# A change to a kernel

A Trainium2 kernel in raw Bass. Each change is traced through the code before it is run; then its result is given, and at the end why.

## The inputs

From the reference program:

~~~python
D_MODEL = 1024
BATCH = 1
SEQ = 1024
DEPTH = 2
GRID_W = 64
CTX_LEN = 256
ROPE_BASE = 10000.0
A_HEADS = 4
A_DQK = D_MODEL // (8 * A_HEADS)
A_DV = 2 * A_DQK
A_WIDTH = A_HEADS * A_DV
A_QK = A_HEADS * 2 * A_DQK
Q_BLOCK = 128
B_HEADS = 4
B_DK = D_MODEL // (4 * B_HEADS)
B_DV = D_MODEL // (4 * B_HEADS)
B_WIDTH = B_HEADS * B_DV
B_QK = B_HEADS * B_DK
RET_CHUNK = 128
RET_LOG_GAMMA = tuple(math.log(1.0 - 2.0 ** (-5 - h)) for h in range(B_HEADS))
C_GROUPS = 4
C_WIDTH = D_MODEL // 4
C_GW = C_WIDTH // C_GROUPS
POOL_WINDOWS = (2, 4, 8, 16)
D_WIDTH = D_MODEL // 4
CONV_K = 31
MIX_WIDTH = A_WIDTH + B_WIDTH + C_WIDTH + D_WIDTH
D_FF = ((8 * D_MODEL + 3 * 256 - 1) // (3 * 256)) * 256
COL_SIZES = (A_QK, A_WIDTH, B_QK, B_WIDTH, A_QK, B_QK, B_WIDTH, B_WIDTH, C_WIDTH, 2 * D_WIDTH)
CTX_COLS = A_QK + A_WIDTH + B_QK + B_WIDTH
IN_COLS = sum(COL_SIZES)
kernel_name = 'hybrid_diffusion_parallel_groups'
_drawn_inputs = setup_inputs
def setup_inputs(seed: int = 0) -> dict:
    key = jax.random.key(seed)
    ks = jax.random.split(key, 28)
    L, D = DEPTH, D_MODEL
    def nrm(k, shape, s):
        return jax.random.normal(k, shape, jnp.float32) * s
    def gain(k, shape):
        return 1.0 + 0.1 * jax.random.normal(k, shape, jnp.float32)
    return {
        'x': nrm(ks[0], (BATCH, SEQ, D), 1.0),
        'c': nrm(ks[1], (BATCH, D), 1.0),
        'ctx': nrm(ks[2], (BATCH, CTX_LEN, D), 1.0),
        'c_ctx': nrm(ks[3], (D,), 1.0),
        'w_ada': nrm(ks[4], (L, D, 6 * D), 0.5 * D ** -0.5),
        'b_ada': nrm(ks[5], (L, 6 * D), 0.02),
        'g_pre_mix': gain(ks[6], (L, D)),
        'g_post_mix': gain(ks[7], (L, D)),
        'g_pre_ffn': gain(ks[8], (L, D)),
        'g_post_ffn': gain(ks[9], (L, D)),
        'w_in': nrm(ks[10], (L, D, IN_COLS), D ** -0.5),
        'w_out': nrm(ks[11], (L, MIX_WIDTH, D), MIX_WIDTH ** -0.5),
        'lam_q1': nrm(ks[12], (L, A_DQK), 0.1),
        'lam_k1': nrm(ks[13], (L, A_DQK), 0.1),
        'lam_q2': nrm(ks[14], (L, A_DQK), 0.1),
        'lam_k2': nrm(ks[15], (L, A_DQK), 0.1),
        'g_subln': gain(ks[16], (L, A_DV)),
        'w_pool': nrm(ks[17], (L, C_GROUPS, C_GW, C_GW), C_GW ** -0.5),
        's_pool': 0.5 + 0.1 * jax.random.normal(ks[18], (L, C_WIDTH), jnp.float32),
        'conv_w': nrm(ks[19], (L, CONV_K, 1, D_WIDTH), CONV_K ** -0.5),
        'conv_b': nrm(ks[20], (L, D_WIDTH), 0.02),
        'conv_ln_g': gain(ks[21], (L, D_WIDTH)),
        'conv_ln_b': nrm(ks[22], (L, D_WIDTH), 0.02),
        'w_conv_out': nrm(ks[23], (L, D_WIDTH, D_WIDTH), D_WIDTH ** -0.5),
        'w_ffn_gate': nrm(ks[24], (L, D, D_FF), D ** -0.5),
        'w_ffn_up': nrm(ks[25], (L, D, D_FF), D ** -0.5),
        'w_ffn_down': nrm(ks[26], (L, D_FF, D), D_FF ** -0.5),
    }
def setup_inputs(seed=0):
    import zlib
    import numpy as np
    out = dict(_drawn_inputs(seed))
    spreads = {}
    factors = {'lam_q1': 26.857,
     'lam_k1': 5.361,
     'lam_q2': 8.0,
     'lam_k2': 200.0,
     'conv_b': 8.0,
     'conv_ln_g': 2.724,
     'conv_ln_b': 35.899,
     'g_subln': 3.816,
     's_pool': 3.522}
    for name, (base, spread) in spreads.items():
        noise = np.random.default_rng([zlib.crc32(name.encode()), seed]).standard_normal(out[name].shape)
        drawn = base * np.exp(spread * noise) if base else spread * noise
        out[name] = jnp.asarray(drawn.astype(out[name].dtype))
    for name, factor in factors.items():
        out[name] = (out[name] * factor).astype(out[name].dtype)
    return out
~~~

## The kernel

This version passes the check below. Parts that the changes do not touch are left out, as marked.

~~~python
import math
from contextlib import ExitStack
import numpy as np
import concourse.bass as bass
from concourse import mybir
ALU = mybir.AluOpType
ACT = mybir.ActivationFunctionType
AX = mybir.AxisListType
F32 = mybir.dt.float32
F16 = mybir.dt.float16
P = 128
D = 1024
KD = D // P
LAYERS = 2
CTX, LAT = 256, 1024
TOK = CTX + LAT
NTILE = TOK // P
# ... lines 18 to 25 left out
PADW = HALF + CTX + HALF + LAT + HALF
SEG = ((HALF, 0, CTX), (2 * HALF + CTX, CTX, LAT))
WS, XS = 64.0, 16.0
UNS = 1.0 / (WS * XS)
H, U, G, Y = 0, 8, 16, 24
CD_UNITS, B_UNITS, A_UNITS = 6, 10, 6
# ... lines 32 to 43 left out
def spans(t0):
    return [(a, min(a + 512, TOK)) for a in range(t0, TOK, 512)]
class Chain:
    def __init__(self, eng, s):
        self.eng, self.s, self.base, self.k = eng, s, 0, 0
    def link(self, ins):
        ins.then_inc(self.s, 1)
        self.k += 1
        self.eng.wait_ge(self.s, self.base + self.k)
    def enter(self, r, per):
        self.outer = self.base + self.k
        self.base, self.k = self.outer + r * per, 0
    def leave(self, n, per):
        assert self.k == per, (self.k, per)
        self.base, self.k = self.outer + n * per, 0
def build(nc, a, out):
    with ExitStack() as ctx:
        def sb(name, shape, dt=F32):
            return ctx.enter_context(nc.sbuf_tensor(name, shape, dt))
        def sem(name):
            return ctx.enter_context(nc.semaphore(name))
        R = sb("R", [P, 32, TOK])
        X = sb("X", [P, 4 * PADW])
        stage = sb("stage", [P, 2, KD, P])
        whi = sb("whi", [P, 2, KD, P], F16)
        wlo = sb("wlo", [P, 2, KD, P], F16)
        ident = sb("ident", [P, P])
        ones = sb("ones", [P, P])
        perm = sb("perm", [P, P])
        SW = sb("SW", [P, 768])
        T = sb("T", [P, 1024])
        small = sb("small", [P, LAYERS, SM_W])
# ... lines 76 to 81 stand in the diff
        nhalf = tiny[:, 0:1]
        epsv = tiny[:, 1:3]
        smax = tiny[:, 4:8].rearrange("p (b c) -> p b c", b=2)
        nbias = tiny[:, 8:12].rearrange("p (b c) -> p b c", b=2)
        den = tiny[:, 12:16].rearrange("p (b c) -> p b c", b=2)
        beta = tiny[:, 24:26]
        st8 = sb("st8", [P, 4, 8])
        rl, rinv = st8[:, 3, 0:4], st8[:, 3, 4:8]
        PS = ctx.enter_context(nc.psum_tensor("PS", [P, 8, 512], F32))
        R16 = R[:, :, :].rearrange("p r t -> p (r t)").bitcast(F16).rearrange("p (r t) -> p r t", r=32)
        PSF = PS[:, :, :].rearrange("p b t -> p (b t)")
        def hl(row, part, c0, c1):
            return R16[:, row, part * TOK + c0:part * TOK + c1]
        def hlr(row, n, part, c0, w):
            return R16[:, row:row + n, bass.ds(part * TOK + c0, w)]
        def slot(s, t0=0):
            return PSF[:, 1536 * s:1536 * s + TOK - t0]
# ... lines 99 to 101 left out
        def vv(l, kind, norm, stream, d):
            return vec[:, l, kind, norm, stream, d:d + 1]
        def xrow(i):
            return X[:, i * PADW:i * PADW + TOK]
# ... lines 106 to 132 left out
        PER_LAYER = dict(
# ... lines 134 to 136 left out
            states_zero=1, tr_ps=NTILE, v_tok=NTILE, k_tok=NTILE, vw=NTILE, kv_ps=NTILE, state=NTILE - 1, kv_fwd=NTILE - 1,
            state_fwd=NTILE - 1,
            sc_ps=NTILE, masked=NTILE, y_ps=NTILE, y_mid=NTILE, y_sq=NTILE, y_var=NTILE, y_pow=NTILE, y_norm=NTILE,
            yt_ps=NTILE, yb_sum=NTILE, yb_hi=NTILE, yb_done=NTILE,
            a_tab=64, perm_ps=12, rot=12, rot_hi=12, rot_lo=12, stk_ps=48, stk_act=24, stk_dve=24,
# ... lines 142 to 148 stand in the diff
        ffn_ring_landed = [sem(f"ffn_ring_landed{j}") for j in range(2)]
        ring_landed = [sem(f"ring_landed{j}") for j in range(3)]
        for l in range(LAYERS):
            for run in (("c", "l") if l < LAYERS - 1 else ("l",)):
                for n in "scores nbias exps w wt_ps wt_hi wt_lo pv o_sum o_var o_pow o_norm ot_ps ot_hi ot_done".split():
                    S[f"{n}_{run}{l}"] = sem(f"{n}_{run}_{l}")
        X16 = X[:, :].bitcast(F16)
# ... lines 156 to 167 left out
        def unit0(l, stage, part=0):
# ... lines 169 to 187 left out
        def row_lat(l, after_mix=True):
            return CTX if l == LAYERS - 1 else 0
        block = ctx.enter_context(nc.Block())
        B_ORDER = [1, 0] + list(range(NTILE - 1, CT - 1, -1))
        def fwd_products(i):
            return sum(t < NTILE - 1 for t in B_ORDER[:i + 1])
        def first_tok(l):
# ... lines 195 to 200 stand in the diff
            runs = [("l", CT, NTILE - CT, NTILE)]
            return runs if first_tok(l) else [("c", 0, CT, CT)] + runs
        def key_groups(nk):
            return [(g, min(4, nk - g)) for g in range(0, nk, 4)]
        def turned(p, w):
            return PS[:, 6, 0:w] if p < 2 else PSF[:, 1536 + TOK:1536 + TOK + w]
# ... lines 207 to 222 left out
        def pairs(eng, n, body, start=0):
            for i in range(2 * start):
                body(i, i, 0)
            if n > 2 * start + 2:
                with eng.Fori(start, n // 2 - 1) as r:
                    for j in range(2):
                        body(2 * r + j, j, r)
            for j in range(2):
                body(n - 2 + j, j, n // 2 - 1)
        @block.sync
        def _(sp):
            sp.dma_start(small[:, :, :], a["small"]).then_inc(S["smalls"], 16)
            sp.dma_start(csil[:, :, :], a["c2"]).then_inc(S["smalls"], 16)
# ... lines 236 to 248 stand in the diff
                             a["w_ada"][bass.ds(i + ADA_F0, 1)].rearrange("a p k m -> p (a k) m")
                             ).then_inc(ffn_ring_landed[j], 16)
            def stream(u0, n, K, src, then=None):
                start = 0
                if u0 == 0:
                    for j in range(2):
                        sp.dma_start(stage[:, j, 0:K, :], src[j]).then_inc(w_landed[j], 16)
# ... lines 256 to 258 left out
                with sp.Fori(start, n // 2) as r:
                    for j in range(2):
                        sp.wait_ge(S["w_lo"], 2 * r + (u0 + j - 1))
# ... lines 262 to 265 left out
            for l in range(LAYERS):
# ... lines 267 to 269 left out
                else:
                    sp.wait_ge(S["h_rows"], 2 * KD * l)
                    sp.wait_ge(S["stk_ps"], at("stk_ps", l-1) + 4 * 2 * (len(spans(0)) + len(spans(first_tok(l - 1)))))
                for j in range(2):
                    sp.dma_start(R[:, Y + j, :], a["cnt"][j]).then_inc(S["cd_tab"], 16)
# ... lines 275 to 279 left out
                for j in range(2):
                    sp.dma_start(xrow(2 + j), a["ropeB"][j]).then_inc(S["b_tab"], 16)
                sp.wait_ge(S["tr_ps"], at("tr_ps", l) + NTILE)
                sp.dma_start(RB[:, 0:1024], a["dmask"]).then_inc(S["d_tab"], 16)
                sp.wait_ge(S["yb_done"], at("yb_done", l) + NTILE - first_tok(l) // P)
                for j in range(2):
                    sp.dma_start(xrow(2 + j), a["ropeA"][j]).then_inc(S["a_tab"], 16)
# ... lines 287 to 291 left out
                sp.wait_ge(S["vec_ready"], 2 * l + 1)
# ... lines 293 to 303 left out
                for q, nf in enumerate(FPARTS):
                    gu, down = a["w_gu"][l][2 * f0:2 * (f0 + nf)], a[f"w_down{q}"][l]
                    if l or q:
                        stream(unit0(l, "gu", q), 2 * nf, KD, gu)
# ... lines 308 to 314 stand in the diff
                            modulation(j, j)
                        stream(unit0(l, "gu", q) + 2, 2 * nf - 2, KD, gu[2:2 * nf], lambda r, j: modulation(2 * r + (2 + j), j))
                        stream(unit0(l, "down", q), KD, nf, down, lambda r, j: modulation(2 * r + (2 * nf + j), j))
                    f0 += nf
            for d in range(KD):
                sp.wait_ge(S["h_rows"], 2 * KD * LAYERS - KD + d + 1)
                sp.dma_start(out[d], R[:, H + d, CTX:TOK]).then_inc(S["out_done"], 16)
            sp.wait_ge(S["out_done"], 16 * KD)
# ... lines 323 to 355 stand in the diff
                NG, keys = len(groups), nk * P
                def scores(r, h, c):
                    n = 4 * r + h
                    if not (isinstance(r, int) and n == 0):
                        pe.wait_ge(s("exps"), 2 * n + (c - 1))
                    if c and NG == 3 and not (isinstance(r, int) and n < 2):
# ... lines 362 to 367 left out
                def turn(r, h, p):
# ... lines 369 to 372 left out
                    if p == 2:
                        pe.wait_ge(s("exps"), 2 * n + 4 if not (isinstance(r, int) and n == 4 * nt - 1) else 2 * n + 2)
# ... lines 375 to 447 left out
            for i in range(ADA_FIRST):
                pe.wait_ge(ada_landed[i % 8], 32)
                for k in range(KD):
                    last = mm(PSF[:, 3072 + 2 * i:3074 + 2 * i], R[:, G + i, k * P:(k + 1) * P],
                              csil[:, k, :], start=(k == 0), stop=(k == KD - 1))
                last.then_inc(S["ada_used"], 1)
            pe.wait_ge(S["consts"], 32)
            for l in range(LAYERS):
# ... lines 456 to 464 stand in the diff
                pe.wait_ge(S["pooled"], at("pooled", l) + 2)
                for j in range(2):
                    for c, (c0, c1) in enumerate(sp0):
# ... lines 468 to 470 left out
                        mm(PS[:, 6 + n % 2, 0:c1 - c0], wpool[:, j, :], R[:, Y + 2 + j, c0:c1],
# ... lines 472 to 474 left out
                pe.wait_ge(S["slot_free"], u0 + 16)
# ... lines 476 to 516 left out
                def products(i):
                    pe.wait_ge(S["vw"], at("vw", l) + i + 1)
                    pe.wait_ge(S["k_tok"], at("k_tok", l) + i + 1)
                    if i >= 2:
                        pe.wait_ge(S["state"], at("state", l) + i - 1)
                        pe.wait_ge(S["kv_fwd"], at("kv_fwd", l) + fwd_products(i - 2))
                    for dr, vw in enumerate((T[:, 512:1024], vw_fwd)):
                        for q in range(2):
                            if (i < NTILE - 1, B_ORDER[i] < NTILE - 1)[dr]:
                                last = mm(PS[:, KV_BANKS[dr][i % 2], q * P:(q + 1) * P],
                                          T[:, (i % 2) * 256 + q * P:(i % 2) * 256 + (q + 1) * P],
                                          vw[:, (i % 2) * 256 + q * P:(i % 2) * 256 + (q + 1) * P], start=True, stop=True)
                    last.then_inc(S["kv_ps"], 1)
# ... lines 530 to 583 left out
                for u in range(A_UNITS):
                    gemm_unit(u0 + 16 + u, u % 2, KD, U, 0 if u < 2 or u >= 4 else t0)
                    for m, (i, c0, c1) in enumerate(rotary(l)):
                        if i == u - 1:
                            pe.wait_ge(S["slot_free"], u0 + 16 + u)
# ... lines 589 to 593 left out
                for n, (m, i, j, c0, c1) in enumerate(stacks(l)):
                    w = c1 - c0
                    pe.wait_ge(S["rot_lo"], at("rot_lo", l) + m + 1)
                    if n == 2:
                        pe.wait_ge(S["slot_free"], u0 + NIN)
# ... lines 599 to 614 left out
                pe.wait_ge(S["vt_done"], at("vt_done", l) + NTILE)
                for run, t_first, nt, nk in attend_runs(l):
                    attend(l, run, t_first, nt, nk)
                    pe.wait_ge(S[f"ot_done_{run}{l}"], nt)
# ... lines 619 to 638 stand in the diff
            A = nc.scalar.activation
            own = Chain(act, S["act_own"])
            def hi_part(v, j, K):
                act.wait_ge(w_landed[j], 8 * v + (16 - 8 * j))
                if not (isinstance(v, int) and v < 2):
                    act.wait_ge(S["units"], v - 1)
                A(whi[:, j, 0:K, :], stage[:, j, 0:K, :], ACT.Copy, scale=WS).then_inc(S["w_hi"], 1)
            def units(u0, n, evac):
                def body(i, j, r):
                    nxt = u0 + i + 1
                    if isinstance(i, int):
                        if nxt < len(UK):
                            hi_part(nxt, 1 - j, UK[nxt])
                    else:
                        hi_part(nxt, 1 - j, UK[u0 + 1])
# ... lines 654 to 677 stand in the diff
                NG, keys = len(groups), nk * P
                def exps(r, h, c):
                    n = 4 * r + h
                    act.wait_ge(s("nbias"), 2 * n + (c + 1))
                    if not (isinstance(r, int) and n < 2):
                        act.wait_ge(s("w"), n - 1)
                    A((P1, P2)[c][h % 2][:, 0:keys], slot(c)[:, 0:keys], ACT.Exp, scale=SCORE,
                      bias=nbias[:, h % 2, c:c + 1], accum_out=den[:, h % 2, c:c + 1]).then_inc(s("exps"), 1)
                def wt_hi(r, h, p):
# ... lines 687 to 692 left out
                    A(WTb(h, p)[:, 0, 0:w], turned(p, w), ACT.Copy).then_inc(s("wt_hi"), 1)
                def out_hi(r):
                    act.wait_ge(s("ot_ps"), r + 1)
                    A(hlr(Y, 2, 0, (t_first + r) * P, P), PS[:, 6, 0:256].rearrange("p (j t) -> p j t", j=2),
                      ACT.Copy, scale=sm(l, "g_sub")).then_inc(s("ot_hi"), 1)
# ... lines 698 to 717 left out
            A(T[:, 768:784], csil[:, :, :].rearrange("p k s -> p (k s)"), ACT.Tanh, scale=0.5).then_inc(S["c_tanh"], 1)
            act.wait_ge(S["lam_dots"], 1)
            A(lamv[:, 4:8], lamv[:, 0:4], ACT.Exp).then_inc(S["lam_exp"], 1)
            act.wait_ge(S["h_in"], 16 * KD)
            for d in range(KD):
                if d >= 2:
# ... lines 724 to 737 stand in the diff
                        last = A(dst[:, p0:p0 + n], slot(j, t0)[:, c0 - t0:c0 - t0 + n], kind,
                                 scale=UNS if r == 0 else UNS * 0.5)
                    last.then_inc(S["slot_free"], 1)
                for r in range(CD_UNITS // 2):
                    for j in range(2):
                        u = u0 + 2 * r + j
                        hi_part(u + 1, 1 - j, KD)
                        act.wait_ge(S["units"], u + 1)
# ... lines 746 to 748 left out
                units(u0 + 6, 4, lambda i, j, r: A(R[:, bass.ds(G + i, 1), :], slot(j), ACT.Copy,
                                                   scale=UNS).then_inc(S["slot_free"], 1))
                units(u0 + 10, 2, lambda i, j, r: A(R[:, G + 4 + i, t0:], slot(j, t0), ACT.Copy,
                                                    scale=UNS).then_inc(S["slot_free"], 1))
                units(u0 + 12, 4, lambda i, j, r: A(R[:, bass.ds(G + 6 + i, 1), t0:], slot(j, t0), ACT.Tanh,
                                                    scale=UNS * 0.5).then_inc(S["gate_tanh"], 1))
                for j in range(2):
                    for c, (c0, c1) in enumerate(sp0):
                        n = j * len(sp0) + c
                        act.wait_ge(S["pool_ps"], at("pool_ps", l) + n + 1)
                        A(hl(Y + 4 + j, 0, c0, c1), PS[:, 6 + n % 2, 0:c1 - c0], ACT.Copy,
                          scale=sm(l, "s_pool", j)).then_inc(S["pool_hi"], 1)
                for j in range(2):
                    act.wait_ge(S["centered"], at("centered", l) + j + 1)
                    A(xrow(j)[:, t0:], R[:, Y + 6 + j, t0:], ACT.Square).then_inc(S["cd_sq"], 1)
                act.wait_ge(S["var_ps"], at("var_ps", l) + 1)
                A(xrow(2)[:, t0:], slot(1, t0), ACT.Sqrt, scale=1.0 / 256, bias=epsv[:, 1:2]).then_inc(S["ln_root"], 1)
                for j in range(2):
                    act.wait_ge(S["zed"], at("zed", l) + j + 1)
                    A(xrow(j)[:, t0:], R[:, Y + 6 + j, t0:], ACT.Tanh, scale=0.5).then_inc(S["zed_tanh"], 1)
                for e in range(2):
                    for c, (c0, c1) in enumerate(sp0):
                        n = e * len(sp0) + c
                        act.wait_ge(S["pw_ps"], at("pw_ps", l) + n + 1)
                        A(hl(Y + 6 + e, 0, c0, c1), PS[:, 6 + n % 2, 0:c1 - c0], ACT.Copy,
                          scale=XS * 0.5).then_inc(S["pw_hi"], 1)
# ... lines 775 to 794 left out
                def gated_hi(n):
                    t = n + tq
                    act.wait_ge(S["yb_sum"], at("yb_sum", l) + n + 1)
                    A(hlr(Y + 2, 2, 0, t * P, P), R[:, G + 6:G + 8, t * P:(t + 1) * P], ACT.Copy,
                      scale=XS * 0.5 * UNS).then_inc(S["yb_hi"], 1)
                for n in range(NTILE - tq):
# ... lines 801 to 805 left out
                    A(SW[:, 0:512], ysum[n % 2], ACT.Square).then_inc(S["y_sq"], 1)
                for n in (NTILE - tq - 2, NTILE - tq - 1):
                    gated_hi(n)
                for v in range(A_UNITS):
                    u = u0 + 16 + v
                    hi_part(u + 1, 1 - v % 2, KD)
                    act.wait_ge(S["units"], u + 1)
                    if v < 4:
                        tr = 0 if v < 2 else t0
                        A(arow(v)[:, tr:TOK], slot(v % 2, tr), ACT.Copy, scale=UNS * XS).then_inc(S["slot_free"], 1)
                    elif v == 5:
                        for j in range(2):
                            A(arow(4 + j), slot(j), ACT.Copy, scale=UNS * XS).then_inc(S["slot_free"], 1)
                    for m, (i, c0, c1) in enumerate(rotary(l)):
                        if i == v - 1:
                            act.wait_ge(S["rot"], at("rot", l) + m + 1)
                            A(arow16(i, 2 * c0, c0 + c1), T[:, 512:512 + c1 - c0], ACT.Copy).then_inc(S["rot_hi"], 1)
                for n, (m, i, j, c0, c1) in enumerate(stacks(l)):
                    if n % 2 == 0:
                        act.wait_ge(S["stk_ps"], at("stk_ps", l) + n + 1)
                        A((Kst, Qst)[i // 2][:, 4 * (i % 2) + j, c0:c1], PS[:, STACK_BANKS[n % 4], 0:c1 - c0],
                          ACT.Copy).then_inc(S["stk_act"], 1)
                for t in range(NTILE):
                    act.wait_ge(S["vt_ps"], at("vt_ps", l) + t + 1)
                    A(Vst[:, t, :, 0, :], PS[:, VALUE_BANKS[t % 4], 0:256].rearrange("p (h e) -> p h e", h=HA),
                      ACT.Copy).then_inc(S["vt_hi"], 1)
                for run, t_first, nt, nk in attend_runs(l):
                    attend(l, run, t_first, nt, nk)
                def out_evac(i, j, r):
                    act.wait_ge(S["sq_used"], i + (KD * (4 * l + 1) - 1))
# ... lines 836 to 846 stand in the diff
                        if j == 0:
                            act.wait_ge(S["slot_free"], i + (unit0(l, "gu", q) - 1))
                            A(xrow(1)[:, t0:], slot(0, t0), ACT.Tanh, scale=UNS * 0.5).then_inc(S["g_tanh"], 1)
                        else:
                            act.wait_ge(S["slot_free"], i + (unit0(l, "gu", q) + 1))
                            A(hlr(G + r, 1, 0, t0, TOK - t0) if isinstance(r, int) else
                              R16[:, bass.ds(G + r, 1), t0:TOK], xrow(3)[:, t0:], ACT.Copy).then_inc(S["ffn_hi"], 1)
                    def down_evac(i, j, r):
                        if q == 0:
                            A(R[:, bass.ds(Y + i, 1), t0:], slot(j, t0), ACT.Copy, scale=UNS).then_inc(S["slot_free"], 1)
                        elif q == len(FPARTS) - 1:
                            act.wait_ge(S["slot_free"], i + (unit0(l, "down", q) + 1))
                            act.wait_ge(S["sq_used"], i + (KD * (4 * l + 3) - 1))
                            A(xrow(2 + j)[:, t0:], R[:, bass.ds(Y + i, 1), t0:], ACT.Square).then_inc(S["sq_ready"], 1)
# ... lines 861 to 870 stand in the diff
            RED = nc.vector.tensor_reduce
            own = Chain(dve, S["dve_own"])
            def lo_part(v, j, K):
                dve.wait_ge(S["w_hi"], v + 1)
                STT(wlo[:, j, 0:K, :], stage[:, j, 0:K, :], WS, whi[:, j, 0:K, :],
                    ALU.mult, ALU.subtract).then_inc(S["w_lo"], 1)
            def units(u0, n, evac, wait=True):
                def body(i, j, r):
                    nxt = u0 + i + 1
                    if isinstance(i, int):
                        if nxt < len(UK):
                            lo_part(nxt, 1 - j, UK[nxt])
                    else:
                        lo_part(nxt, 1 - j, UK[u0 + 1])
# ... lines 885 to 917 stand in the diff
                    last.then_inc(S["h_rows"], 1)
            def attend(l, run, t_first, nt, nk):
                s = lambda n: S[f"{n}_{run}{l}"]
                groups = key_groups(nk)
                NG, keys = len(groups), nk * P
                def maxima(r, h, c):
# ... lines 924 to 928 left out
                    TS(nbias[:, h % 2, c:c + 1], smax[:, h % 2, c:c + 1], -SCORE, lamv[:, 12 + l:13 + l] if c == 0 else None,
                       ALU.mult, ALU.add if c == 0 else ALU.bypass).then_inc(s("nbias"), 1)
# ... lines 931 to 935 left out
                def combine(r, h):
# ... lines 937 to 944 left out
                    STT(Wt[h % 2][:, 0:keys], P2[h % 2][:, 0:keys], beta[:, 0:1], P1[h % 2][:, 0:keys],
                        ALU.mult, ALU.add).then_inc(s("w"), 1)
# ... lines 947 to 997 left out
            def modulation(group, first, n, col):
# ... lines 999 to 1003 left out
                for b in range(n // KD):
                    l, m = divmod(first // KD + b, 6)
                    norm, kind = divmod(m, 3)
# ... lines 1007 to 1016 left out
                last.then_inc(S["vec_ready"], 1)
# ... lines 1018 to 1020 left out
            RED(lamv[:, 0:4], T[:, 256:384].rearrange("p (m e) -> p m e", m=4), AX.X, ALU.add).then_inc(S["lam_dots"], 1)
# ... lines 1022 to 1024 left out
            TS(cs, cs, 0.5, None, ALU.mult).then_inc(S["csil"], 1)
# ... lines 1026 to 1029 left out
            own.link(TT(lamv[:, 8:10], e2[:, :, 0], e2[:, :, 1], ALU.subtract))
            own.link(TT(lamv[:, 14:16], s2[:, :, 0], s2[:, :, 1], ALU.max))
            for l in range(LAYERS):
                own.link(TS(lamv[:, 10 + l:11 + l], lamv[:, 8 + l:9 + l], -1.0, -LAM_INIT[l], ALU.mult, ALU.add))
                own.link(TS(sm(l, "g_sub"), sm(l, "g_sub"), XS * (1.0 - LAM_INIT[l]), None, ALU.mult))
# ... lines 1035 to 1040 stand in the diff
                t0 = first_tok(l)
                sp0 = spans(t0)
                u0 = unit0(l, "in")
                scale_rows(l, 0, 0)
                for i in range(CD_UNITS):
                    lo_part(u0 + i + 1, (i + 1) % 2, KD)
                dve.wait_ge(S["slot_free"], u0 + 6)
# ... lines 1048 to 1056 left out
                def tap(n):
                    for x, (j, (p0, c0, w)) in enumerate(lanes):
# ... lines 1059 to 1061 left out
                        if isinstance(n, int) and n == 0:
                            TS(acc, src, wv, sm(l, "conv_b", j), ALU.mult, ALU.add).then_inc(S["conv"], 1)
                        else:
                            dve.wait_ge(S["conv"], at("conv", l) + NL * n + (x + 1 - NL))
                            STT(acc, src, wv, acc, ALU.mult, ALU.add).then_inc(S["conv"], 1)
                tap(0)
                def b_step(first_tap, gate, row0):
                    def f(i, j, r):
                        for x in range(3):
                            tap(3 * i + (first_tap + x))
                        if gate:
                            dve.wait_ge(S["gate_tanh"], at("gate_tanh", l) + i + 1)
                            row = R[:, bass.ds(G + 6 + i, 1), t0:]
# ... lines 1075 to 1220 left out
                for v in range(A_UNITS):
                    lo_part(u0 + 16 + v + 1, (v + 1) % 2, KD)
                    for m, (i, c0, c1) in enumerate(rotary(l)):
                        if i != v - 1:
                            continue
                        w, row = c1 - c0, arow(i)
# ... lines 1227 to 1254 left out
                for q, nf in enumerate(FPARTS):
                    def ffn_evac(i, j, r):
# ... lines 1257 to 1259 left out
                        else:
                            dve.wait_ge(S["units"], i + (unit0(l, "gu", q) + 1))
                            dve.wait_ge(S["slot_free"], i + unit0(l, "gu", q))
                            STT(xrow(3)[:, t0:], xrow(2)[:, t0:], 2.0 ** -17, slot(1, t0), ALU.mult, ALU.mult).then_inc(S["slot_free"], 1)
                            dve.wait_ge(S["ffn_hi"], at("ffn_hi", l) + r + (done + 1))
                            TT(R16[:, bass.ds(G + r, 1), TOK + t0:2 * TOK], xrow(3)[:, t0:].rearrange("p (a t) -> p a t", a=1),
                               R16[:, bass.ds(G + r, 1), t0:TOK], ALU.subtract).then_inc(S["ffn_lo"], 1)
                    def down_evac(i, j, r):
                        if q:
                            dve.wait_ge(S["units"], i + (unit0(l, "down", q) + 1))
                            row = R[:, bass.ds(Y + i, 1), t0:]
                            STT(row, slot(j, t0).rearrange("p (a t) -> p a t", a=1), UNS, row,
                                ALU.mult, ALU.add).then_inc(S["slot_free"], 1)
# ... lines 1273 to 1275 left out
                if l == 0:
                    modulation(2, ADA_F0, ADA_FFN, 3072)
                    dve.wait_ge(S["vec_ready"], 3)
# ... lines 1279 to 1283 left out
        def _(pool):
            TT = nc.gpsimd.tensor_tensor
            own = Chain(pool, S["pool_own"])
            def add_squares(inst, t0):
                for d in range(KD):
                    q = KD * inst + d
# ... lines 1290 to 1308 stand in the diff
                gaps = [(0, HALF), (HALF + CTX, HALF), (PADW - HALF, HALF)] if not t0 else \
                    [(0, 2 * HALF + CTX), (PADW - HALF, HALF)]
                for g0, n in gaps:
# ... lines 1312 to 1316 left out
                for j in range(2):
                    pool.wait_ge(S["slot_free"], u0 + 1 + j)
# ... lines 1319 to 1337 left out
                for n in range(NTILE - t0 // P):
                    pool.wait_ge(S["y_var"], at("y_var", l) + n + 1)
                    TT(st8[:, 2, :], st8[:, 3, :], nhalf[:, 0:1].to_broadcast([P, 8]), ALU.pow).then_inc(S["y_pow"], 1)
                for run, t_first, nt, nk in attend_runs(l):
                    with pool.Fori(0, nt) as r:
# ... lines 1343 to 1350 stand in the diff
    row, col = (tok // 64).astype(f), (tok % 64).astype(f)
    def rope(d):
        nf = d // 4
        inv = (f(10000.0) ** (-np.arange(nf, dtype=f) / f(nf))).astype(f)
        ang = np.concatenate([row[:, None] * inv, col[:, None] * inv], axis=-1).astype(f)
# ... lines 1356 to 1374 left out
    rtab = np.zeros((P, 18))
# ... lines 1376 to 1386 left out
        for n, c0 in ((CTX, 0), (LAT, CTX)):
# ... lines 1388 to 1441 left out
~~~

## The check

Each version is built for the chip and then run in the instruction-level simulator with its race detector on. The run must end, and the outputs must be finite and agree with the reference within bounds. A version can fail by a data race, a semaphore race, a deadlock, NaN or inf, wrong values, a read of memory that it has not written, or a refusal by the build. The simulator fills memory that was never written with NaN and refuses most reads of bytes that still belong to an earlier tile.

## Change 1, to the kernel above

~~~diff
--- before.py
+++ after.py
@@ -76,6 +76,7 @@
         vec = sb("vec", [P, LAYERS, 3, 2, 2, KD])
         csil = sb("csil", [P, KD, 2])
         bada = sb("bada", [P, 48])
+        per_tok = sb("per_tok", [P, 2, NTILE])
         tiny = sb("tiny", [P, 44])
         lamv = tiny[:, 8:24]
         rtab = tiny[:, 26:44]
@@ -142,7 +143,7 @@
             vt_ps=NTILE, vt_hi=NTILE, vt_done=NTILE, g_tanh=NF, ffn_hi=NF, ffn_lo=NF)
         S = {n: sem(n) for n in
              ("consts smalls b_ada csil c_tanh lam_dots lam_exp ada_used vec_ready small_const w_hi w_lo units "
-              "slot_free act_own dve_own pool_own h_in out_done sq_ready sq_used sumsq root u_scaled u_hi u_done h_rows").split()}
+              "slot_free act_own dve_own pool_own h_in out_done sq_ready sq_used sumsq mean_sq root diag spread inv y_scaled u_scaled u_pool u_shifted u_hi u_done h_rows").split()}
         S |= {n: sem(n) for n in PER_LAYER}
         ada_landed = [sem(f"ada_landed{i}") for i in range(8)]
         w_landed = [sem(f"w_landed{j}") for j in range(2)]
@@ -195,6 +196,14 @@
             return CTX if l == LAYERS - 1 else 0
         def segs(l):
             return SEG[1:] if first_tok(l) else SEG
+        POOL_ROWS = (3, 6)
+        SUMMED = [0, 1, 3, 5, 7]
+        def by_vector(base, d):
+            return base // KD * (KD - len(POOL_ROWS)) + sum(x not in POOL_ROWS for x in range(d + 1))
+        def by_pool(base, d):
+            return base // KD * len(POOL_ROWS) + sum(x in POOL_ROWS for x in range(d + 1))
+        def wrow(d):
+            return xrow((2, 3, 0)[d % 3])
         def streams(t0):
             return [(0, CTX, TOK)] if t0 else [(1, 0, CTX), (0, CTX, TOK)]
         def attend_runs(l):
@@ -236,13 +245,13 @@
             sp.dma_start(T[:, 0:256], a["lam"]).then_inc(S["smalls"], 16)
             sp.dma_start(bada[:, 0:ADA_FIRST], a["b_ada"][:, 0:ADA_FIRST]).then_inc(S["b_ada"], 16)
             sp.dma_start(ones[:, :], a["ones"]).then_inc(S["smalls"], 16)
+            for name, dst in (("ident", ident), ("rtab", rtab)):
+                sp.dma_start(dst[:, :], a[name]).then_inc(S["consts"], 16)
             for d in range(KD):
                 sp.dma_start(R[:, H + d, :], a["x"][d]).then_inc(S["h_in"], 16)
             for i in range(ADA_FIRST):
                 sp.dma_start(R[:, G + i, 0:1024].rearrange("p (k m) -> p k m", k=KD), a["w_ada"][i]
                              ).then_inc(ada_landed[i % 8], 16)
-            for name, dst in (("ident", ident), ("rtab", rtab)):
-                sp.dma_start(dst[:, :], a[name]).then_inc(S["consts"], 16)
             def modulation(i, j):
                 sp.wait_ge(S["ada_used"], i + (ADA_F0 - 1))
                 sp.dma_start(ffn_ring[j].rearrange("p (k m) -> p k m", k=KD),
@@ -308,7 +317,7 @@
                         stream(unit0(l, "down", q), KD, nf, down)
                     else:
                         stream(unit0(l, "gu", q), 2, KD, gu[0:2])
-                        sp.wait_ge(S["sumsq"], 3)
+                        sp.wait_ge(S["u_done"], 2 * KD)
                         sp.wait_ge(S["vec_ready"], 2)
                         sp.dma_start(bada[:, 0:ADA_FFN], a["b_ada"][:, ADA_F0:ADA_F0 + ADA_FFN]).then_inc(S["b_ada"], 16)
                         for j in range(2):
@@ -323,33 +332,56 @@
         @block.tensor
         def _(pe):
             mm = nc.tensor.matmul
-            def gemm_unit(u, j, K, row0, t0):
+            def gemm_unit(u, j, K, row0, t0, rows_from=None):
                 pe.wait_ge(S["w_lo"], u + 1)
                 if not (isinstance(u, int) and u < 2):
                     pe.wait_ge(S["slot_free"], u - 1)
+                def products(k, c0, c1):
+                    for q, (w, part) in enumerate(((whi, 0), (whi, 1), (wlo, 0))):
+                        last = mm(slot(j, t0)[:, c0 - t0:c1 - t0], w[:, j, k, :], hl(row0 + k, part, c0, c1),
+                                  start=(k == 0 and q == 0), stop=(k == K - 1 and q == 2))
+                    return last
+                if rows_from is None:
+                    for c0, c1 in spans(t0):
+                        for k in range(K):
+                            last = products(k, c0, c1)
+                else:
+                    for k in range(K):
+                        pe.wait_ge(S["u_done"], rows_from + k + 1)
+                        for c0, c1 in spans(t0):
+                            last = products(k, c0, c1)
+                last.then_inc(S["units"], 1)
+            def gemm(u0, n, K, row0, t0, then=lambda i, j, r: None, rows_from=None):
+                def body(i, j, r):
+                    first = isinstance(i, int) and i == 0
+                    gemm_unit(i + u0, j, K, row0, t0, rows_from if first else None)
+                    then(i, j, r)
+                pairs(pe, n, body, start=int(u0 == 0 or rows_from is not None))
+            def per_token(row, t0, d):
+                for x in range((TOK - t0) // P):
+                    last = mm(PS[:, 7, x * KD + d:x * KD + d + 1], row[:, t0 + x * P:t0 + (x + 1) * P], ones[:, 0:1],
+                              start=True, stop=True)
+                return last
+            def spread(inst, t0):
+                pe.wait_ge(S["diag"], inst + 1)
                 for c0, c1 in spans(t0):
-                    o = slot(j, t0)[:, c0 - t0:c1 - t0]
-                    for k in range(K):
-                        for q, (w, part) in enumerate(((whi, 0), (whi, 1), (wlo, 0))):
-                            last = mm(o, w[:, j, k, :], hl(row0 + k, part, c0, c1),
-                                      start=(k == 0 and q == 0), stop=(k == K - 1 and q == 2))
-                last.then_inc(S["units"], 1)
-            def gemm(u0, n, K, row0, t0, then=lambda i, j, r: None):
-                def body(i, j, r):
-                    gemm_unit(i + u0, j, K, row0, t0)
-                    then(i, j, r)
-                pairs(pe, n, body, start=int(u0 == 0))
+                    last = mm(slot(0, t0)[:, c0 - t0:c1 - t0], ones[:, :], xrow(1)[:, c0:c1], start=True, stop=True)
+                last.then_inc(S["spread"], 1)
+            def sum_rows(inst, t0):
+                if inst in SUMMED:
+                    pe.wait_ge(S["sq_used"], KD * (inst + 1))
+                    per_token(xrow(0), t0, 0).then_inc(S["sumsq"], 1)
+                else:
+                    for d in range(KD):
+                        pe.wait_ge(S["sq_ready"], KD * inst + d + 1)
+                        per_token(xrow(2 + d % 2), t0, d).then_inc(S["sq_used"], 1)
+                spread(inst, t0)
             def ffn_modulation(i, j, turn):
                 pe.wait_ge(ffn_ring_landed[j], 16 * turn + 16)
                 for k in range(KD):
                     last = mm(PSF[:, bass.ds(2 * i + 3072, 2)], ffn_ring[j][:, k * P:(k + 1) * P], csil[:, k, :],
                               start=(k == 0), stop=(k == KD - 1))
                 last.then_inc(S["ada_used"], 1)
-            def sum_rows(inst, t0):
-                pe.wait_ge(S["sq_used"], KD * (inst + 1))
-                for c0, c1 in spans(t0):
-                    last = mm(slot(0, t0)[:, c0 - t0:c1 - t0], ones[:, :], xrow(0)[:, c0:c1], start=True, stop=True)
-                last.then_inc(S["sumsq"], 1)
             def attend(l, run, t_first, nt, nk):
                 s = lambda n: S[f"{n}_{run}{l}"]
                 groups = key_groups(nk)
@@ -456,9 +488,9 @@
                 t0 = first_tok(l)
                 sp0 = spans(t0)
                 u0 = unit0(l, "in")
+                pe.wait_ge(S["inv"], 4 * l + 1)
+                gemm(u0, CD_UNITS, KD, U, t0, rows_from=2 * KD * l)
                 pe.wait_ge(S["u_done"], 2 * KD * l + KD)
-                pe.wait_ge(S["root"], 4 * l + 1)
-                gemm(u0, CD_UNITS, KD, U, t0)
                 gemm(u0 + 6, 4, KD, U, 0)
                 gemm(u0 + 10, 6, KD, U, t0)
                 pe.wait_ge(S["cd_tab"], at("cd_tab", l) + 64)
@@ -619,20 +651,20 @@
                 gemm(unit0(l, "out"), KD, KD, Y, t0)
                 pe.wait_ge(S["slot_free"], unit0(l, "out") + KD)
                 sum_rows(4 * l + 1, t0)
-                pe.wait_ge(S["root"], 4 * l + 2)
+                pe.wait_ge(S["inv"], 4 * l + 2)
                 sum_rows(4 * l + 2, t0)
-                pe.wait_ge(S["u_done"], 2 * KD * (l + 1))
+                pe.wait_ge(S["inv"], 4 * l + 3)
                 for q, nf in enumerate(FPARTS):
                     with_ada = l == 0 and q == 0
                     gemm(unit0(l, "gu", q), 2 * nf, KD, U, t0,
-                         *([ffn_modulation] if with_ada else []))
+                         *([ffn_modulation] if with_ada else []), **({} if q else {"rows_from": 2 * KD * l + KD}))
                     pe.wait_ge(S["ffn_lo"], at("ffn_lo", l) + sum(FPARTS[:q + 1]))
                     gemm(unit0(l, "down", q), KD, nf, G, t0,
                          *([lambda i, j, r: ffn_modulation(i + 2 * nf, j, r + nf)] if with_ada else []))
                 pe.wait_ge(S["slot_free"], unit0(l + 1, "in"))
                 sum_rows(4 * l + 3, t0)
                 if l < LAYERS - 1:
-                    pe.wait_ge(S["root"], 4 * l + 4)
+                    pe.wait_ge(S["inv"], 4 * l + 4)
                     sum_rows(4 * l + 4, t0)
         @block.scalar
         def _(act):
@@ -654,24 +686,20 @@
                     act.wait_ge(S["units"], nxt)
                     evac(i, j, r)
                 pairs(act, n, body)
-            def root(inst, t0):
-                act.wait_ge(S["sumsq"], inst + 1)
-                A(xrow(1)[:, t0:], slot(0, t0), ACT.Sqrt, scale=1.0 / D, bias=epsv[:, 0:1]).then_inc(S["root"], 1)
+            def spread_out(inst, t0):
+                act.wait_ge(S["spread"], inst + 1)
+                A(xrow(1)[:, t0:], slot(0, t0), ACT.Copy).then_inc(S["inv"], 1)
             def squares_of_h(inst, t0, first_rows):
                 for d in range(KD):
                     q = KD * inst + d
                     act.wait_ge(S["h_rows"], first_rows + d + 1)
                     act.wait_ge(S["sq_used"], q - 1)
                     A(xrow(2 + d % 2)[:, t0:], R[:, H + d, t0:], ACT.Square).then_inc(S["sq_ready"], 1)
-            def modulate(l, norm, t0):
+            def modulated_hi(l, norm, t0):
+                base = KD * (2 * l + norm)
                 for d in range(KD):
-                    act.wait_ge(S["u_scaled"], KD * (2 * l + norm) + d + 1)
-                    row = xrow(2 + d % 2)
-                    for st, c0, c1 in streams(t0):
-                        last = A(row[:, c0:c1], row[:, c0:c1], ACT.Identity,
-                                 scale=vv(l, 0, norm, st, d), bias=vv(l, 1, norm, st, d))
-                    own.link(last)
-                    A(hl(U + d, 0, t0, TOK), row[:, t0:], ACT.Copy).then_inc(S["u_hi"], 1)
+                    act.wait_ge(S["u_shifted"], base + d + 1)
+                    A(hl(U + d, 0, t0, TOK), wrow(d)[:, t0:], ACT.Copy).then_inc(S["u_hi"], 1)
             def attend(l, run, t_first, nt, nk):
                 s = lambda n: S[f"{n}_{run}{l}"]
                 groups = key_groups(nk)
@@ -724,14 +752,13 @@
                     act.wait_ge(S["sq_used"], d - 1)
                 A(xrow(2 + d % 2), R[:, H + d, :], ACT.Square).then_inc(S["sq_ready"], 1)
             act.wait_ge(S["small_const"], 3)
-            root(0, 0)
+            spread_out(0, 0)
             hi_part(0, 0, UK[0])
             for l in range(LAYERS):
                 t0 = first_tok(l)
                 sp0 = spans(t0)
                 u0 = unit0(l, "in")
-                act.wait_ge(S["vec_ready"], 2 * l + 1)
-                modulate(l, 0, t0 * 0)
+                modulated_hi(l, 0, 0)
                 def cd_evac(i, j, r):
                     kind, dst = ((ACT.Copy, Gpad[:, 2 + j, :]), (ACT.Tanh, Gpad[:, j, :]), (ACT.Copy, Xpad[:, j, :]))[r]
                     for p0, c0, n in segs(l):
@@ -836,11 +863,10 @@
                     A(xrow(2 + j)[:, t0:], slot(j, t0), ACT.Square, scale=UNS).then_inc(S["sq_ready"], 1)
                     A(R[:, bass.ds(U + i, 1), t0:], slot(j, t0), ACT.Copy, scale=UNS).then_inc(S["slot_free"], 1)
                 units(unit0(l, "out"), KD, out_evac)
-                root(4 * l + 1, t0)
+                spread_out(4 * l + 1, t0)
                 squares_of_h(4 * l + 2, t0, 2 * KD * l)
-                root(4 * l + 2, t0)
-                act.wait_ge(S["vec_ready"], 2 * l + 2)
-                modulate(l, 1, t0)
+                spread_out(4 * l + 2, t0)
+                modulated_hi(l, 1, t0)
                 done = 0
                 for q, nf in enumerate(FPARTS):
                     def ffn_evac(i, j, r):
@@ -861,10 +887,10 @@
                     units(unit0(l, "gu", q), 2 * nf, ffn_evac)
                     units(unit0(l, "down", q), KD, down_evac)
                     done += nf
-                root(4 * l + 3, t0)
+                spread_out(4 * l + 3, t0)
                 if l < LAYERS - 1:
                     squares_of_h(4 * l + 4, t0, 2 * KD * l + KD)
-                    root(4 * l + 4, t0)
+                    spread_out(4 * l + 4, t0)
         @block.vector
         def _(dve):
             TS, TT, STT = nc.vector.tensor_scalar, nc.vector.tensor_tensor, nc.vector.scalar_tensor_tensor
@@ -885,33 +911,52 @@
                     evac(i, j, r)
                 pairs(dve, n, body)
             def inverse_root(inst, t0):
+                n = (TOK - t0) // P
+                if inst in SUMMED:
+                    dve.wait_ge(S["sumsq"], SUMMED.index(inst) + 1)
+                    total = PS[:, 7, 0:n * KD:KD]
+                else:
+                    dve.wait_ge(S["sq_used"], KD * (inst + 1))
+                    total = per_tok[:, 1, 0:n]
+                    own.link(RED(total, PS[:, 7, 0:n * KD].rearrange("p (t d) -> p t d", d=KD), AX.X, ALU.add))
+                TS(per_tok[:, 0, 0:n], total, 1.0 / D, 1e-6, ALU.mult, ALU.add).then_inc(S["mean_sq"], 1)
                 dve.wait_ge(S["root"], inst + 1)
-                own.link(nc.vector.reciprocal(xrow(1)[:, t0:], xrow(1)[:, t0:]))
+                if inst:
+                    dve.wait_ge(S["inv"], inst)
+                TT(xrow(1)[:, t0:].rearrange("p (t c) -> p t c", c=P),
+                   ident[:, :].rearrange("p (t c) -> p t c", t=1).to_broadcast([P, n, P]),
+                   per_tok[:, 1, 0:n].rearrange("p (t c) -> p t c", c=1).to_broadcast([P, n, P]),
+                   ALU.mult).then_inc(S["diag"], 1)
+                dve.wait_ge(S["inv"], inst + 1)
             def scale_rows(l, norm, t0):
                 base = KD * (2 * l + norm)
                 def lo(d):
                     dve.wait_ge(S["u_hi"], base + d + 1)
-                    TT(hl(U + d, 1, t0, TOK), xrow(2 + d % 2)[:, t0:], hl(U + d, 0, t0, TOK),
+                    TT(hl(U + d, 1, t0, TOK), wrow(d)[:, t0:], hl(U + d, 0, t0, TOK),
                        ALU.subtract).then_inc(S["u_done"], 1)
                 for d in range(KD):
+                    if d not in POOL_ROWS:
+                        if d >= 3:
+                            dve.wait_ge(S["u_done"], base + d - 2)
+                        TT(wrow(d)[:, t0:], R[:, H + d, t0:], xrow(1)[:, t0:], ALU.mult).then_inc(S["u_scaled"], 1)
                     if d >= 2:
-                        dve.wait_ge(S["u_done"], base + d - 1)
-                    else:
-                        dve.wait_ge(S["sq_used"], KD * (4 * l + 2 * norm + 1))
-                    TT(xrow(2 + d % 2)[:, t0:], R[:, H + d, t0:], xrow(1)[:, t0:], ALU.mult).then_inc(S["u_scaled"], 1)
-                    if d:
-                        lo(d - 1)
+                        lo(d - 2)
+                lo(KD - 2)
                 lo(KD - 1)
             def add_to_h(l, norm, row0, t0):
-                TT(R[:, row0, t0:], R[:, row0, t0:], xrow(1)[:, t0:], ALU.mult).then_inc(S["dve_own"], 1)
-                own.k += 1
+                base = KD * (2 * l + norm)
+                def scale(d):
+                    if d < KD and d not in POOL_ROWS:
+                        TT(R[:, row0 + d, t0:], R[:, row0 + d, t0:], xrow(1)[:, t0:], ALU.mult).then_inc(S["dve_own"], 1)
+                        own.k += 1
+                scale(0)
                 for d in range(KD):
                     mark = own.base + own.k
-                    if d + 1 < KD:
-                        TT(R[:, row0 + d + 1, t0:], R[:, row0 + d + 1, t0:], xrow(1)[:, t0:],
-                           ALU.mult).then_inc(S["dve_own"], 1)
-                        own.k += 1
-                    dve.wait_ge(S["dve_own"], mark)
+                    scale(d + 1)
+                    if d in POOL_ROWS:
+                        dve.wait_ge(S["y_scaled"], by_pool(base, d))
+                    else:
+                        dve.wait_ge(S["dve_own"], mark)
                     for st, c0, c1 in streams(t0):
                         last = STT(R[:, H + d, c0:c1], R[:, row0 + d, c0:c1], vv(l, 2, norm, st, d),
                                    R[:, H + d, c0:c1], ALU.mult, ALU.add)
@@ -1035,6 +1080,7 @@
                 own.link(TS(sm(l, "s_pool", 0, 2), sm(l, "s_pool", 0, 2), XS, None, ALU.mult))
             own.link(TS(lamv[:, 12:14], lamv[:, 14:16], 0.0, -1.0, ALU.max, ALU.mult))
             lo_part(0, 0, UK[0])
+            dve.wait_ge(S["consts"], 32)
             inverse_root(0, 0)
             modulation(0, 0, ADA_FIRST, 3072)
             for l in range(LAYERS):
@@ -1290,19 +1336,46 @@
                     pool.wait_ge(S["sq_ready"], q + 1)
                     if d == 0:
                         if inst:
-                            pool.wait_ge(S["sumsq"], inst)
+                            pool.wait_ge(S["sumsq"], SUMMED.index(inst))
                         nc.gpsimd.tensor_copy(xrow(0)[:, t0:], xrow(2)[:, t0:]).then_inc(S["sq_used"], 1)
                     else:
                         pool.wait_ge(S["sq_used"], q)
                         TT(xrow(0)[:, t0:], xrow(0)[:, t0:], xrow(2 + d % 2)[:, t0:], ALU.add).then_inc(S["sq_used"], 1)
+            def root(inst, t0):
+                n = (TOK - t0) // P
+                pool.wait_ge(S["mean_sq"], inst + 1)
+                TT(per_tok[:, 1, 0:n], per_tok[:, 0, 0:n], nhalf[:, 0:1].to_broadcast([P, n]), ALU.pow).then_inc(S["root"], 1)
+            def scale_y(l, norm, row0, t0):
+                pool.wait_ge(S["inv"], 4 * l + 2 * norm + 2)
+                for d in POOL_ROWS:
+                    TT(R[:, row0 + d, t0:], R[:, row0 + d, t0:], xrow(1)[:, t0:], ALU.mult).then_inc(S["y_scaled"], 1)
+            def modulate(l, norm, t0):
+                base = KD * (2 * l + norm)
+                pool.wait_ge(S["inv"], 4 * l + 2 * norm + 1)
+                pool.wait_ge(S["vec_ready"], 2 * l + norm + 1)
+                for d in range(KD):
+                    row = wrow(d)
+                    if d in POOL_ROWS:
+                        pool.wait_ge(S["u_done"], base + d - 2)
+                        TT(row[:, t0:], R[:, H + d, t0:], xrow(1)[:, t0:], ALU.mult).then_inc(S["u_pool"], 1)
+                        pool.wait_ge(S["u_pool"], by_pool(base, d))
+                    else:
+                        pool.wait_ge(S["u_scaled"], by_vector(base, d))
+                    for st, c0, c1 in streams(t0):
+                        last = nc.gpsimd.tensor_scalar(row[:, c0:c1], row[:, c0:c1], vv(l, 0, norm, st, d),
+                                                       vv(l, 1, norm, st, d), ALU.mult, ALU.add)
+                    last.then_inc(S["u_shifted"], 1)
             pool.memset(nhalf[:, :], -0.5).then_inc(S["small_const"], 1)
             pool.memset(epsv[:, 0:1], 1e-6).then_inc(S["small_const"], 1)
             pool.memset(epsv[:, 1:2], 1e-5).then_inc(S["small_const"], 1)
             pool.memset(beta[:, :], 0.0)
+            pool.wait_ge(S["small_const"], 3)
             add_squares(0, 0)
+            root(0, 0)
             for l in range(LAYERS):
                 t0 = first_tok(l)
                 u0 = unit0(l, "in")
+                modulate(l, 0, 0)
                 pool.wait_ge(S["u_done"], 2 * KD * l + KD)
                 if l:
                     pool.wait_ge(S["slot_free"], u0)
@@ -1343,8 +1416,16 @@
                         pool.wait_ge(S[f"o_var_{run}{l}"], r + 1)
                         TT(st8[:, 2, 0:4], st8[:, 1, 0:4], nhalf[:, 0:1].to_broadcast([P, 4]),
                            ALU.pow).then_inc(S[f"o_pow_{run}{l}"], 1)
-                for inst in range(4 * l + 1, 4 * l + (5 if l < LAYERS - 1 else 4)):
-                    add_squares(inst, t0)
+                add_squares(4 * l + 1, t0)
+                root(4 * l + 1, t0)
+                scale_y(l, 0, U, t0)
+                root(4 * l + 2, t0)
+                modulate(l, 1, t0)
+                add_squares(4 * l + 3, t0)
+                root(4 * l + 3, t0)
+                scale_y(l, 1, Y, t0)
+                if l < LAYERS - 1:
+                    root(4 * l + 4, t0)
 def _tables():
     f = np.float32
     tok = np.arange(LAT)
~~~

### Trace

1. The diff, in order.
 - SBUF: adds `per_tok` [P, 2, 10], 80 bytes per partition.
 - Semaphores: adds `mean_sq diag spread inv y_scaled u_pool u_shifted`.
 - Helpers: `POOL_ROWS` (3, 6), `SUMMED` [0, 1, 3, 5, 7], `by_vector`, `by_pool`, and `wrow` over xrow 2, 3, 0.
 - SP: the `consts` DMAs move ahead of `x` and `w_ada`; `sumsq` 3 becomes `u_done` 16.
 - PE: `gemm_unit` gains `rows_from`; `per_token` writes PSUM bank 7; `spread` writes slot 0 from xrow(1); `inv` waits replace `root` waits.
 - ACT: `root` becomes `spread_out`, and `modulate` becomes `modulated_hi`.
 - DVE: `inverse_root` builds a diagonal in xrow(1); `scale_rows` and `add_to_h` skip rows 3 and 6; a `consts` wait is added.
 - Pool: gains `root`, `scale_y` and `modulate`; `add_squares` now runs only for the summed instances.

2. Space and legality. Growth is 80 bytes and `SM_W` is left out, so no total can be formed. Pool's new operands (`per_tok`, `nhalf`, X rows, R rows, `vec`) are all in SBUF, so the rule that GpSimd cannot reach PSUM is kept. DVE reads bank 7 as the one PSUM input of each instruction.

3. Arithmetic of the new norm. `per_token` puts the tile-x sums at column `x * KD + d`. A summed instance reads `PS[:, 7, 0:n * KD:KD]`; the others reduce `(t d)` over d. With n = 10, columns 0 to 79 are used. The diagonal is `ident` times `per_tok[p, t]`, and ones against it gives, in every partition, the value for token column c. Blocks start at t0 + 128x, agreeing with `xrow(1)[:, t0:]`. The values are right.

4. PSUM groups with k outside spans. In `rows_from` mode spans 0, 512 and 1024 lie in banks 0, 1 and 2. The Trainium skill's PSUM page says a first matmul clears the written-bits of its own bank only. Each bank holds one group, so the interleaving does not break accumulation.

5. Row ring in `scale_rows`. Row d = 3 is Pool's, into xrow(2): it waits `u_done` base + 1, set by `lo(0)`, the last reader of that row. Row d = 4 on DVE waits base + 2, and d = 7 waits base + 5, set by `lo(4)` in trip 6. Does a lo wait on work behind it? `lo(3)` runs in trip 5 and needs Pool row 3, which needs only base + 1, already set. This ring drains.

6. Counts on `sq_used`. Pool gives 8 for instances 0, 1, 3, 5, 7 and PE gives 8 for 2, 4, 6. Pool's instance 3 starts after `root(2)`, which follows `sq_used` 24 through `mean_sq`. The two incrementing engines are therefore ordered. The `sumsq` indices 1, 2, 3, 4 for instances 1, 3, 5, 7 name the previous sum, as xrow(0) reuse needs.

7. xrow(1) reuse. Pool's `scale_y` reads it; DVE passes `y_scaled` for row 6 in `add_to_h` before its next diagonal. Slot 0 is read by `spread_out`, and PE waits `inv` 4l + 1 or 4l + 3 before the gemm writes it again.

8. Start-up, walked engine by engine. What must happen before the first `diag` increment? Only `inverse_root` increments `diag`. On DVE the order is `lo_part(0, 0, UK[0])`, then `dve.wait_ge(S["consts"], 32)`, then `inverse_root(0, 0)`. The consts wait is met: the two DMAs give 32 and stand ahead of the `x` loads.

9. `lo_part(0, ...)` begins with `dve.wait_ge(S["w_hi"], v + 1)`, so it needs `w_hi` >= 1. The increment is in `hi_part`: `ACT.Copy, scale=WS).then_inc(S["w_hi"], 1)`. For unit 0 that is ACT's `hi_part(0, 0, UK[0])`, standing directly after `spread_out(0, 0)`.

10. `spread_out(0, 0)` begins `act.wait_ge(S["spread"], inst + 1)`, so ACT stops until `spread` >= 1. That increment is in PE's `spread`, whose first line is `pe.wait_ge(S["diag"], inst + 1)`, that is `diag` >= 1.

11. The chain closes on itself: DVE at `lo_part` waits for `w_hi` from ACT; ACT at `spread_out` waits for `spread` from PE; PE at `spread` waits for `diag` from DVE, which stands behind `lo_part`. All three values are 0. Pool cannot break it: `root(0, 0)` waits `mean_sq` >= 1, which is also in `inverse_root`, behind the same `lo_part`.

12. Could something else free it? Before the change ACT's `root(0, 0)` waited only `sumsq`, given by PE after Pool's squares, with no DVE step; ACT went on to `hi_part` and DVE was freed. The change puts DVE work between sum and spread while the order on both queues stays. A hidden earlier `hi_part(0)` would do unit 0 twice and shift the `w_hi` count that `lo_part` relies on, so the printed call is the one. The call `sum_rows(0, 0)` is in left-out lines, but wherever it stands its `spread` needs `diag`. The Trainium skill's architecture page has each engine run its own instruction stream and meet the others only through semaphores, so ACT does not pass its wait to reach `hi_part`.

13. Remaining places. `add_to_h` marks: at d = 3 and d = 6 the wait is `y_scaled`, at d = 4 and d = 7 the mark already includes `scale(d)`. SP's `u_done` 16 needs no later DMA. In `pairs` with start 1, CD has 6 > 4, so `Fori(1, 2)` is followed by the last two. No fault here.

14. Weighing. Space and later ordering remain minor doubts. The cycle of steps 8 to 11 is met at start-up on every schedule, before any output row is made. The forecast is a deadlock among DVE, ACT and PE at the first norm.

Verdict before the run: it deadlocks (chance of passing: 3 in 100).

### Result

The version deadlocked.

~~~text
DeadlockException: Deadlock detected!
simulate(): machine quiescent with 31 timeline(s) still parked — deadlock:
  core 0 I-11532: parked on SemWait { wait: SyncWait { sync_type: semaphore, id: 125, ant_name: Some("spread"), wait_mode: sem_ge_imm, wait_value: Some(1), wait_reg: None }, receive_overhead_ns: 8 }
  core 0 I-13787: parked on SemWait { wait: SyncWait { sync_type: semaphore, id: 110, ant_name: Some("w_hi"), wait_mode: sem_ge_imm, wait_value: Some(1), wait_reg: None }, receive_overhead_ns: 7 }
[cut]
~~~

## Trying a fix

Steps 8 to 11 found this cycle: the parked `spread` >= 1 is ACT in `spread_out(0, 0)`, and `w_hi` >= 1 is DVE in `lo_part(0, 0, UK[0])`; the rest of the message is cut. DVE's diagonal must precede its weight split, which frees ACT without any weight load.

~~~diff
--- before.py
+++ after.py
@@ -1080,7 +1080,7 @@
                 own.link(TS(sm(l, "s_pool", 0, 2), sm(l, "s_pool", 0, 2), XS, None, ALU.mult))
             own.link(TS(lamv[:, 12:14], lamv[:, 14:16], 0.0, -1.0, ALU.max, ALU.mult))
-            lo_part(0, 0, UK[0])
             dve.wait_ge(S["consts"], 32)
             inverse_root(0, 0)
+            lo_part(0, 0, UK[0])
             modulation(0, 0, ADA_FIRST, 3072)
             for l in range(LAYERS):
~~~

`inverse_root(0, 0)` now needs only the squares, Pool's `root` and the `consts` loads, so `diag`, `spread` and `inv` follow, ACT reaches `hi_part`, and `lo_part` runs once `w_hi` is 1. It still precedes unit 1's split, so the `w_lo` count keeps its order. No space or semaphore is added. The remaining risk is a race or wait that the start-up deadlock hid, in later norms or left-out lines; passing is more likely than not. Chance of passing: 77 in 100.

The patched version passed the check.

The run confirms that diagonal before weight split removes the deadlock; it was not run on a chip. The patch cures the cycle and keeps the new norm as it is. The cause's "must precede" holds only while ACT keeps its order: ACT could instead issue `hi_part` before its `spread` wait, provided that unit 0's weight load, whose call is in left-out lines, does not wait for the norm. "needs only the squares, Pool's `root` and the `consts` loads" is false: `inverse_root` also waits for `sumsq` >= 1 from PE and, at its end, for `inv` >= 1 from ACT.

## Why change 1 failed

The rule is that a wait may not stand ahead of work that its own fulfilment needs. It comes from the code's waits, together with the Trainium skill's architecture page: engines have their own instruction streams and meet only through semaphores.

The old kernel kept `root(0, 0)` before `hi_part` safely, because PE gave `sumsq` after Pool's squares with no DVE step. A chip would likely hang as well (not run).

The trace in hindsight. The forecast was right, and by the true cause. Steps 8 to 11 decided it, and the message names two of the waits that they link.

Step 12 rested partly on left-out lines, the place of `sum_rows(0, 0)` and the chance of an earlier `hi_part(0)`; the `w_hi` wait, still parked at 1, settles that no earlier increment came. Step 2 left the space total open; the build reached simulation, so that doubt is closed. Step 5's "needs only base + 1" leaves out that Pool's row 3 also stands behind the `inv` and `vec_ready` waits and behind rows 0 to 2 on Pool's queue; its conclusion that the ring drains is borne out by the patched run. The later ordering of steps 5 to 7 and 13 was not reached in the failing run; the patched version, which differs only in the place of one DVE call, ran through it and passed the check.

To carry over. When a change inserts another engine's work between a producer and an existing wait, follow the new chain of waits back through each engine's queue, and look at what already stands before each link and what the stopped engine still owes behind its wait.
